# A change to a kernel

A Trainium2 kernel in raw Bass. Each change is traced through the code before it is run; then its result is given, and at the end why.

## The inputs

From the reference program:

~~~python
D_MODEL = 1024
BATCH = 1
SEQ = 256
DEPTH = 2
HEAD_DIM = 64
ATT_HEADS = D_MODEL // 128
ATT_WIDTH = ATT_HEADS * HEAD_DIM
DILATED_CONFIGS = ((128, 1), (512, 4), (2048, 16))
BLOCK = 128
ROPE_THETA = 10000.0
RWKV_HEAD = 64
RWKV_HEADS = D_MODEL // 128
RWKV_WIDTH = RWKV_HEADS * RWKV_HEAD
DECAY_LORA = 64
AAA_LORA = 64
GATE_LORA = 128
RWKV_COLS = 3 * RWKV_WIDTH + DECAY_LORA + AAA_LORA + GATE_LORA
GMLP_CHUNK = 128
GMLP_GROUPS = 8
GMLP_WIDTH = D_MODEL // 2
GMLP_GROUP_DIM = GMLP_WIDTH // GMLP_GROUPS
N_BRANCH = 3
IN_COLS = 3 * ATT_WIDTH + RWKV_COLS + 2 * GMLP_WIDTH + N_BRANCH * D_MODEL
D_FF = 2816
CONV_WIDTH = 3
RMS_EPS = 1e-6
LN_EPS = 1e-5
GN_EPS = 64e-5
N_HEADS = 8
KV_HEADS = 2
GROUP = N_HEADS // KV_HEADS
Q_DIM = N_HEADS * HEAD_DIM
KV_DIM = KV_HEADS * HEAD_DIM
WINDOW = 128
NUM_BUCKETS = 32
MAX_DISTANCE = 128
CONV_DIM = 512
CONV_WIDTH_2 = 31
N_BRANCHES = 2
GATE_DIM = N_BRANCHES * D_MODEL
PLE_DIM = 256
NEG_INF = -1e9
def setup_inputs(seed=0):
    out = dict(first_inputs(seed))
    for name, value in second_inputs(seed + 1).items():
        if name != "x":
            out[name + "_2"] = value
    return out
def setup_inputs(seed=0):
    import zlib
    import numpy as np
    out = dict(_drawn_inputs(seed))
    spreads = {}
    factors = {'norm_mix': 3.244,
     'rwkv_w_up': 8.0,
     'rwkv_a0': 8.0,
     'rwkv_k_k': 6.893,
     'rwkv_k_a': 5.451,
     'rwkv_gn_w': 8.0,
     'rwkv_gn_b': 8.0,
     'gmlp_ln_g': 8.0,
     'gmlp_ln_b': 8.0,
     'gmlp_b_s': 6.561,
     'ffn_conv_b': 8.0,
     'rel_bias_2': 8.0,
     'norm_ffn1_2': 5.476,
     'norm_mix_2': 6.201,
     'q_norm_2': 8.0,
     'k_norm_2': 8.0,
     'sink_2': 8.0,
     'conv_b_2': 12.279,
     'conv_ln_g_2': 20.535,
     'conv_ln_b_2': 20.197,
     'norm_ffn2_2': 6.141,
     'norm_pe_2': 64.0}
    for name, (base, spread) in spreads.items():
        noise = np.random.default_rng([zlib.crc32(name.encode()), seed]).standard_normal(out[name].shape)
        drawn = base * np.exp(spread * noise) if base else spread * noise
        out[name] = __import__('jax').numpy.asarray(drawn.astype(out[name].dtype))
    for name, factor in factors.items():
        out[name] = (out[name] * factor).astype(out[name].dtype)
    return out
~~~

## The kernel

This version passes the check below. Parts that the changes do not touch are left out, as marked.

~~~python
import math
from contextlib import ExitStack
import numpy as np
import concourse.bass as bass
from concourse import mybir
from concourse.alu_op_type import AluOpType as ALU
ACT = mybir.ActivationFunctionType
AX = mybir.AxisListType
F32 = mybir.dt.float32
F32R = mybir.dt.float32r
S = 256
D = 1024
KD = 8
FF = 2816
KF = 22
L = 2
BT = 8
FIRST = 16
CW, CV = 31, 20
STOP = 9
NT1 = 58 * 8 + 24 * 4 + 64 + 44 * 8 + 22 * 8
NT2 = 2 * (44 * 8 + 22 * 8) + 30 * 8 + 32 + 32 + 64 + 64 + 16
NBLK = L * (NT1 + NT2) // BT
NABLK = L * 48 * 8 // BT
CB = BT * 128
RAW, HL, RAWA = 7, 5, 2
U0 = 16512
KB = 1024
I_RWKV = 1536
I_GMLP = I_RWKV + 1792
I_GATE = I_GMLP + 1024
# ... lines 32 to 37 left out
PARG = [("norm_final", 8), ("c", 8)]
def par_columns():
    at, n = {}, 0
    for l in range(L):
        for name, w in PAR1 + PAR2:
            at[name, l] = (n, w)
            n += w
    for name, w in PARG:
        at[name, 0] = (n, w)
        n += w
    return at, n
PARC, NPAR = par_columns()
CST = [("ident", 128), ("bo", 128), ("bom", 128), ("ones", 128), ("one", 1), ("mhalf", 1), ("eps6", 1), ("eps5", 1),
       ("epsg", 1), ("cos", 256), ("sin", 256),
       ("bias1", 256), ("lvl", 7 * 128), ("mk", 256)]
CSTC = {}
# ... lines 54 to 57 left out
NCST = _n
# ... lines 59 to 102 left out
def group_select():
    g = np.zeros((8, 512), np.float32)
    g[np.arange(512) // 64, np.arange(512)] = 1
    return g
class Engine:
    def __init__(self, sem):
        self.sem, self.n, self.todo, self.seen = sem, 0, [], {}
    def op(self, fn, deps=(), inc=True):
        waits = []
        for sem, v in flat(deps):
            if self.seen.get(id(sem), 0) < v:
                self.seen[id(sem)] = v
                waits.append((sem, v))
        if inc:
            self.n += 1
        self.todo.append((waits, fn, self.sem if inc else None))
        return (self.sem, self.n) if inc else None
    def dma(self, out, in_, sem, deps=()):
        waits = []
        for s, v in flat(deps):
            if self.seen.get(id(s), 0) < v:
                self.seen[id(s)] = v
                waits.append((s, v))
        self.todo.append((waits, lambda e: e.dma_start(out, in_), (sem, 16)))
    def emit(self, e):
        for waits, fn, inc in self.todo:
            for sem, v in waits:
                e.wait_ge(sem, v)
            i = fn(e) if fn else None
            if isinstance(inc, tuple):
                i.then_inc(inc[0], 16)
            elif inc is not None:
                i.then_inc(inc, 1)
def flat(d):
    if d is None:
        return []
    if isinstance(d, tuple) and len(d) == 2 and isinstance(d[1], int):
        return [d]
    return [t for x in d for t in flat(x)]
class Free(list):
    def __init__(self, n):
        super().__init__([None] * n)
        self.held = set()
    def __setitem__(self, n, tok):
        super().__setitem__(n, tok)
        self.held.discard(n)
class Ring:
    def __init__(self, aps, ids=None, free=None):
        self.aps, self.i = aps, -1
        self.ids = ids or list(range(len(aps)))
        self.free = Free(len(aps)) if free is None else free
    def left(self):
        return sum(n not in self.free.held for n in self.ids)
    def get(self):
        for _ in self.aps:
            self.i = (self.i + 1) % len(self.aps)
            n = self.ids[self.i]
            if n not in self.free.held:
                break
        assert n not in self.free.held
        self.free.held.add(n)
        return self.aps[self.i], self.free[n], n
def build(nc, T):
    ctx = ExitStack()
    order, aorder = [], []
    with ctx:
        cur = [U0]
        def place(name, cols, dt=F32, at=None, parts=128):
            if at is None:
                at = cur[0]
                cur[0] += -(-cols * 4 // 32) * 32
            return nc.alloc_sbuf_tensor_at(name, [parts, cols], dt, offset=at)
        def sem(name):
            return ctx.enter_context(nc.semaphore(name))
        PE, V, A, G, SP = (Engine(sem(n)) for n in ("s_pe", "s_dve", "s_act", "s_pool", "s_sp"))
# ... lines 178 to 187 left out
        sml = place("sml", 256)
# ... lines 189 to 193 left out
        NU = (229344 - base) // KB
        assert NU >= 107, NU
        ar = place("arena", NU * 256)
        def un(a, n):
            return ar[:, a * 256:(a + n) * 256]
        def alias(name, a, n, dt=F32R):
            return place(name, n * 256, dt, at=base + a * KB)
        lora, wsT, lnb = un(45, 4), un(53, 4), un(61, 4)
        def C(name):
            a, w = CSTC[name]
            return cst[:, a:a + w]
        def P(name, l=0, j=0, n=1):
            a, w = PARC[name, l]
            return par[:, a + j:a + j + n]
        bank = [ctx.enter_context(nc.psum_tensor(f"bank{i}", [128, 512], F32)) for i in range(8)]
        bfree = Free(8)
        def banks(*ids):
            return Ring([bank[i][:, :] for i in ids], list(ids), bfree)
        mainb, wide = banks(0, 1, 3), banks(0, 1, 4, 5, 6, 7)
# ... lines 213 to 219 left out
        def mm(out, l, r, start, stop, deps=(), inc=False):
            return PE.op(lambda e: e.matmul(out, l, r, start=start, stop=stop, skip_group_check=True), deps, inc)
        def tp(out, in_, deps=(), inc=False):
            n = in_.shape[0]
            return PE.op(lambda e: e.transpose(out, in_, C("ident")[0:n, 0:n]), deps, inc)
        def tt(E, out, a, b, op, deps=()):
            return E.op(lambda e: e.tensor_tensor(out, a, b, op), deps)
        def ts(E, out, a, s1, s2, o0, o1=None, deps=()):
            if o1 is None:
                return E.op(lambda e: e.tensor_scalar(out, a, s1, None, o0), deps)
            return E.op(lambda e: e.tensor_scalar(out, a, s1, s2, o0, o1), deps)
        def stt(out, a, s, b, o0, o1, deps=()):
            return V.op(lambda e: e.scalar_tensor_tensor(out=out, in0=a, scalar=s, in1=b, op0=o0, op1=o1), deps)
        def act(out, in_, f, deps=(), bias=None, scale=1.0, acc=None):
            kw = {}
            if bias is not None:
                kw["bias"] = bias
            if acc is not None:
                kw["accum_out"] = acc
            return A.op(lambda e: e.activation(out, in_, f, scale=scale, **kw), deps)
        def cp(E, out, in_, deps=()):
            if E is A:
                return act(out, in_, ACT.Copy, deps)
            return E.op(lambda e: e.tensor_copy(out, in_), deps)
        def rsq(out, v, deps, eps=None):
            t = act(out, v, ACT.Ln, deps, bias=eps)
            return act(out, out, ACT.Exp, t, scale=-0.5)
        def bc(ap, n, shape):
            return ap.unsqueeze(n).broadcast_to(shape)
        MUL, ADD, SUB, MAX = ALU.mult, ALU.add, ALU.subtract, ALU.max
        sides = []
        def tick():
            for s in reversed(list(sides)):
                if next(s, "end") == "end":
                    sides.remove(s)
        def finish(s):
            if s in sides:
                sides.remove(s)
                for _ in s:
                    pass
        def until(cond):
            while not cond():
                yield
        def room(n):
            return until(lambda: gen.left() >= n)
        st = dict(n=0, slow=False, pause=False, dma=0, split=0, hi_free=[None] * HL, raw_free=[None] * RAW, ready={})
        def load_block():
            b = st["dma"]
            if b >= NBLK:
                return
            r = b % RAW
            SP.dma(raw[r][:, :], T["W"][b], s_raw[r], st["raw_free"][r])
            st["dma"] += 1
        def split_block():
            b = st["split"]
            if b < NBLK:
                ld = (s_raw[b % RAW], 16 * (b // RAW + 1))
                st["ready"][b] = (cp(A, hi[b % HL][:, :], raw[b % RAW][:, :], (ld, st["hi_free"][b % HL])),)
            if 0 < b <= NBLK:
                c = b - 1
                r, t1 = c % RAW, st["ready"][c]
                t2 = tt(V, lo[r][:, :], raw[r][:, :], hi[c % HL][:, :].bitcast(F32), SUB,
                        ((s_raw[r], 16 * (c // RAW + 1)), t1))
                st["ready"][c] = (t1, t2)
            st["split"] += 1
        def tile(key, n=1):
            b, i = divmod(st["n"], BT)
            assert i + n <= BT and len(st["ready"][b]) == 2
            order.extend(key if n > 1 else [key])
            st["n"] += n
            cols = slice(i * 128, (i + n) * 128)
            return hi[b % HL][:, cols], lo[b % RAW][:, cols], st["ready"][b], (b if i + n == BT else None)
        def used(b, tok):
            if b is not None:
                st["hi_free"][b % HL] = tok
                st["raw_free"][b % RAW] = tok
                load_block()
                split_block()
                tick()
        def mm3(out, l, r, first, last, deps, inc):
            (l0, l1), (r0, r1) = l, r
            mm(out, l1, r0, first, False, deps)
            mm(out, l0, r0, False, False)
            return mm(out, l0, r1, False, last, (), inc)
        def proj(out, name, l, m, X, deps, nk=KD, inc=True):
            xh, xl, xt = X
            tok = None
            for k in range(nk):
                wh, wl, wt, b = tile((name, l, k, m))
                last = k == nk - 1
                tok = mm3(out, (wh, wl), (xh(k), xl(k)), k == 0, last, (wt, xt[k], deps if k == 0 else ()),
                          (last and inc) or b is not None)
                used(b, tok)
            return tok
# ... lines 314 to 330 left out
        def load_ada():
            b = aq["dma"]
            if b >= NABLK:
                return
            r = b % RAWA
            SP.dma(rada[r][:, :], T["WA"][b], s_ada[r], aq["free"][r])
            aq["dma"] += 1
# ... lines 338 to 412 left out
        def sq_tile(m, dep):
            t = act(sqb[:, m * 256:(m + 1) * 256], xT[:, m * 256:(m + 1) * 256], ACT.Square, (dep, stat["free"]))
            stat["pend"].append((m, t))
# ... lines 416 to 428 left out
        def rstd(dep=()):
            stat_flush()
            t = act(var_t[:, :], statb[:, 0:256], ACT.Sqrt, (stat["tok"], dep, cst0_t), bias=C("eps6"))
            stat["free"] = bfree[3] = t
            return V.op(lambda e: e.reciprocal(rs_t[:, :], var_t[:, :]), (t, dep))
        hdone = dict(pe=None)
        hview = (lambda k: hh[:, k * 256:(k + 1) * 256], lambda k: hl[:, k * 256:(k + 1) * 256])
        def norm(gain, shift, deps, ext=(), r=None):
            if r is None:
                r = rstd((hdone.get("v"), ext))
# ... lines 439 to 454 left out
        LAST = "no norm follows"
        def scaled(gain, view, war):
            return dict(gain=gain, view=view, war=war, toks=[])
        def x_update(m, ps, scalar, deps, nxt=None):
# ... lines 459 to 472 left out
        def out_proj(name, l, X, scalar, nk, deps=(), nxt=None):
            act(sml[:, 192:193], C("one"), ACT.Sqrt, cst_t)
            for p in range(4):
                ps, free, bi = wide.get()
                for j in range(2):
                    tok = proj(ps[:, j * 256:(j + 1) * 256], name, l, 2 * p + j, X, (free, deps), nk)
                stat_flush()
                for j in range(2):
                    t = x_update(2 * p + j, ps[:, j * 256:(j + 1) * 256], scalar(2 * p + j), (tok, deps), nxt)
                wide.free[bi] = t
            hdone["pe"] = tok
            return tok
        for m in range(8):
            sq_tile(m, x_t)
        def load_small(l, deps):
            SP.dma(lora, T["lora"][l], s_lora, deps)
            SP.dma(wsT, T["wsT"][l], s_lora)
            SP.dma(lnb, T["lnb"][l], s_lora)
            SP.dma(bsel[:, 512:640], T["bs"][l], s_lora)
            if l == 0:
                SP.dma(bsel[:, 0:512], T["gsel"], s_lora)
            return (s_lora, 80 if l == 0 else 80 + 64)
        def cb_(a, n, m):
            return un(a, n).rearrange("p (m t) -> p m t", m=m)
# ... lines 497 to 500 left out
        def views(hi_, lo_):
            return (lambda k: hi_[:, k * 256:(k + 1) * 256], lambda k: lo_[:, k * 256:(k + 1) * 256])
# ... lines 503 to 505 left out
        def now():
            return [(E.sem, E.n) for E in (PE, V, A, G)]
        def rwkv(l, zt, lt, out):
# ... lines 509 to 513 left out
            AR = un(29, 8).rearrange("p (q a t) -> p q a t", a=2, t=128)
# ... lines 515 to 518 left out
            lw, gu = lora[:, 0:512], lora[:, 512:1024]
            t_xw = act(za[0:64, :], za[0:64, :], ACT.Tanh, zt[12])
            t_xg = act(zg, zg, ACT.Tanh, zt[13], scale=0.5)
            t_xg = ts(V, zg, zg, 0.5, 0.5, MUL, ADD, t_xg)
            tk = None
            for m in range(4):
                tk = ts(V, kk[:, m * 256:(m + 1) * 256], k[:, m, :], P("rwkv_k_k", l, m), None, MUL, deps=zt[7])
            yield
            t_sq = act(Lc, kk, ACT.Square, tk)
            yield
            for half in range(2):
# ... lines 530 to 534 left out
                for j in range(2):
                    m = 2 * half + j
                    te = act(ld[:, m * 256:(m + 1) * 256], ps[:, j * 256:(j + 1) * 256], ACT.Exp, (tm, par2_t),
                             bias=negw0[:, 4 * l + m:4 * l + m + 1], scale=-1.0)
                gen.free[bi] = te
                ps, free, bi = gen.get()
                for j in range(2):
                    m = 2 * half + j
                    tm = mm(ps[:, j * 256:(j + 1) * 256], lw[64:128, m * 128:(m + 1) * 128], za[64:128, :], True, True,
                            (zt[12], lt, free), inc=True)
                for j in range(2):
                    m = 2 * half + j
                    ta = act(a_[:, m * 256:(m + 1) * 256], ps[:, j * 256:(j + 1) * 256], ACT.Tanh, (tm, par2_t),
                             bias=halfa0[:, 4 * l + m:4 * l + m + 1], scale=0.5)
                gen.free[bi] = ta
                yield
            for half in range(2):
                ps, free, bi = gen.get()
                tm = mm(ps, C("bo"), Lc[:, half * 512:(half + 1) * 512], True, True, (t_sq, free), inc=True)
                t_n = ts(V, Ev[:, half * 512:(half + 1) * 512], ps, 1e-24, None, MAX, deps=tm)
                gen.free[bi] = t_n
            tmL = tm
            t = ts(V, ld, ld, 1e18, None, ALU.min, deps=te)
            yield
            yield
            t = act(ld, ld, ACT.Ln, t, bias=C("one"))
            t_n = act(Ev, Ev, ACT.Ln, t_n)
            t_ld = act(ld, ld, ACT.Exp, t, bias=C("mhalf"), scale=-1.0)
            t_n = act(Ev, Ev, ACT.Exp, t_n, scale=-0.5)
            t_a = ts(V, a_, a_, 0.5, 0.5, MUL, ADD, ta)
            yield
            for half in range(2):
# ... lines 567 to 584 left out
            mid = q8(Lc)[:, :, 63:64]
            t_r = tt(V, q8(Ep), q8(Lc), mid.broadcast_to([128, 8, 128]), SUB, t_L)
            elm = sml[:, 64:68]
            t_el = act(elm.unsqueeze(2), Lc.rearrange("p (m c t) -> p m c t", m=4, c=2)[:, :, 1, 63:64], ACT.Exp, t_L, scale=-1.0)
            t_v = tt(V, Ev, Ep, ld, SUB, (t_r, t_kk))
            yield
            yield
            t_en = act(En, Ep, ACT.Exp, t_r)
            t_ep = act(Ep, Ep, ACT.Exp, (t_v, t_en), scale=-1.0)
            t_ev = act(Ev, Ev, ACT.Exp, t_v, scale=-1.0)
            send = sml[:, 72:76]
            t_se = tt(V, send, q8(Ep)[:, 0:8:2, 127], elm, MUL, (t_ep, t_el))
            yield
            yield from until(lambda: zt[11] and zt[3])
            t_A = stt(AR[:, :, 0, :], q8(kk), -1.0, q8(Ev), MUL, MUL, (t_ev, t_kk))
            t_b = tt(G, kk, kk, a_, MUL, (t_A, t_a))
            nka = sml[:, 193:197]
            t_nka = ts(V, nka, P("rwkv_k_a", l, 0, 4), -1.0, None, MUL, deps=t_v)
            for m in range(4):
                sl = slice(m * 256, (m + 1) * 256)
                t_f = act(ld[:, sl], a_[:, sl], ACT.Identity, (t_a, t_v, t_nka), bias=nka[:, m:m + 1], scale=P("rwkv_k_a", l, m))
            yield
            t_k2 = stt(kT, ld, 1.0, kT, ADD, MUL, (t_f, tk, zt[7]))
            t_R = tt(G, AR[:, :, 1, :], q8(rT), q8(Ep), MUL, (t_ep, zt[:4]))
            t_K = tt(V, Kn, kT, En, MUL, (t_k2, t_en, zt))
            t_B = tt(V, Bn, kk, En, MUL, (t_b, t_en, zt))
            yield
            yield from until(lambda: "ln_done" in out)
            for m in range(4):
                sl = slice(m * 256, (m + 1) * 256)
                t_q = stt(a_[:, sl], r[:, m, :], P("rwkv_r_k", l, m), k[:, m, :], MUL, MUL, (t_k2, t_b, t_f))
            yield
            for half in range(2):
# ... lines 618 to 623 left out
            t_tok = {}
            for name, src, td in (("B", Bn, t_B), ("K", Kn, t_K), ("V", vT, zt[11])):
                for c in range(2 if name == "V" else 1):
                    ps, free, bi = gen.get()
# ... lines 628 to 637 left out
            NB = un(65, 8).rearrange("p (h t) -> p h t", h=8)
            NK = un(73, 8).rearrange("p (h t) -> p h t", h=8)
# ... lines 640 to 650 left out
            for c in range(2):
# ... lines 652 to 671 left out
                for hg in range(2):
                    hs = slice(4 * hg, 4 * hg + 4)
                    N_ = NB[:, hs, 0:128]
# ... lines 675 to 684 left out
                VT = tok["V"][:, c * 512:(c + 1) * 512]
# ... lines 686 to 762 left out
            for half in range(2):
                sl = slice(half * 512, (half + 1) * 512)
                ps, free, bi = gen.get()
                tm = mm(ps, C("bom"), Yt[:, sl], True, True, (Ytok, free), inc=True)
                t_c = tt(V, yc[:, sl], Yt[:, sl], ps, SUB, (tm, war))
                gen.free[bi] = t_c
            t_s = act(y2, yc, ACT.Square, (t_c, war))
            yield
            for half in range(2):
# ... lines 772 to 775 left out
                gen.free[bi] = t_v2
            t_v2 = act(yv, yv, ACT.Exp, t_v2, scale=-0.5)
            yield
            t_y = [tt(V, yc[:, h], yc[:, h], yv[:, h], MUL, t_v2) for h in (slice(0, 512), slice(512, 1024))]
            yield
            t_y1 = [act(y2[:, m * 256:(m + 1) * 256], yc[:, m * 256:(m + 1) * 256], ACT.Identity, (t_y[m // 2], tm),
                        bias=P("rwkv_gn_b", l, m), scale=P("rwkv_gn_w", l, m)) for m in range(4)]
            t_y3 = []
            for h in range(2):
# ... lines 785 to 788 left out
        def attention1(l, qt, vt, out):
# ... lines 790 to 793 left out
            PT = un(14, 6).rearrange("p (h s) -> p h s", h=4)
            nm, rs = sml[:, 80:96], sml[:, 96:112]
            war_s, war_p = out["swap_free"], ()
            for hg in range(2):
# ... lines 798 to 800 left out
                for j in range(4):
# ... lines 802 to 804 left out
                    tm = mm(ps[:, j * 128:(j + 1) * 128], q, k, True, True, (qt, free), inc=(j == 3))
                t0 = stt(S0b, ps.rearrange("p (h s) -> p h s", h=4), 0.125, bc(C("bias1")[:, 128:256], 1, [128, 4, 128]), MUL, ADD,
                         (tm, war_s))
                gen.free[bi] = t0
                for pp in range(2):
                    ps, free, bi = gen.get()
                    for j in range(2):
# ... lines 812 to 814 left out
                        tm = mm(ps[:, j * 256:(j + 1) * 256], q, k, True, True, (qt, free), inc=(j == 1))
                    t1 = stt(S1b[:, 2 * pp:2 * pp + 2, :], ps.rearrange("p (h s) -> p h s", h=2), 0.125,
                             bc(C("bias1"), 1, [128, 2, 256]), MUL, ADD, (tm, war_s))
                    gen.free[bi] = t1
# ... lines 819 to 855 left out
                for pp in range(2):
# ... lines 857 to 864 left out
                    a = cp(A, ysh[po:po + 64, sl], ps[po:po + 64, :], (tm, yfree))
                    v = tt(V, ysl[po:po + 64, sl], ps[po:po + 64, :], ysh[po:po + 64, sl].bitcast(F32), SUB, (a, yfree))
                    gen.free[bi] = (a, v)
                    out["y", hg, pp] = (a, v)
                war_p = tm
                yield
        def need_ada(l, g):
            st["pause"] = False
            while (l, g) not in modt:
                next(modulation)
            return modt[l, g]
        def branch_item(l, n, m, X, Y):
            ps, free, bi = mainb.get()
            hlast = proj(ps[:, 0:256], "w_in", l, ("c", I_GATE + n * D + m * 128), X, free)
            tok = proj(ps[:, 256:512], ("w_branch", n), l, ("c", m * 128), Y, (), nk=4)
            th, tfree, ti = thr.get()
            a = act(th, ps[:, 0:256], ACT.Tanh, (tok, tfree), scale=0.5)
            mg = merged[:, m * 256:(m + 1) * 256]
            t = stt(th, th, 1.0, ps[:, 256:512], ADD, MUL, a)
            mainb.free[bi] = thr.free[ti] = t
            mg_t[m] = thr.free[ti] = tt(V, mg, mg, th, ADD, (t, mg_t[m]))
            return tok, hlast
        thr = Ring([rs_t[:, :], var_t[:, :]])
        merged = un(97, 8)
        mg_t = [None] * 8
        mg_free = [None]
        def merge_split(m, deps, view, toks):
            mg = merged[:, m * 256:(m + 1) * 256]
            a = cp(A, view[0](m), mg, (mg_t[m], deps))
            v = tt(V, view[1](m), mg, view[0](m).bitcast(F32), SUB, (a, deps))
            toks.append((a, v))
        def block1(l, nxt=None):
            if l == 0:
                stat_flush()
            need_ada(l, 0)
            need_ada(l, 1)
            r = rstd() if l == 0 else None
            st["slow"] = False
            dep0 = now()
            if l == 0:
                split_block()
                split_block()
            lt = load_small(l, dep0)
            w3 = wsT.rearrange("p (g i) -> p g i", g=8)
            tw = tt(G, w3, w3, bc(C("mk")[:, 128:256], 1, [128, 8, 128]), MUL, (lt, cst_t))
            gsc = sml[:, 112:120]
            t = stt(gsc, mod[:, l * 48 + 8:l * 48 + 16], 1.0, P("norm_mix", l, 0, 8), ADD, MUL, (modt[l, 1], par_t))
            X = norm(lambda k: gsc[:, k:k + 1], lambda k: mod[:, l * 48 + k:l * 48 + k + 1], (t, modt[l, 0]), dep0, r)
            if l == 0:
                for _ in range(HL - 2):
                    split_block()
            slots = [ar[:, 37 * 256 + i * 514:37 * 256 + (i + 1) * 514].rearrange("p (m t) -> p m t", m=2) for i in range(3)]
            shift = Ring(slots)
            z = cb_(15, 14, 14)
            zt = [None] * 14
            mz = [G.op(lambda e, sl=sl: e.memset(sl[:, :, 0:1], 0.0), dep0) for sl in slots]
            ro, ao = {}, {}
            rw = rwkv(l, zt, lt, ro)
            zc = lambda p: [("w_in", ("c", I_RWKV + (2 * p + j) * 128)) for j in range(2)]
            early = [mainb.get() for _ in range(2)]
            done = proj_many([(ps, free, zc(p)) for p, (ps, free, _) in zip((6, 2), early)], l, X)
            for p in (6, 2, 3, 0, 1, 4, 5):
                if early:
                    (ps, _, bi), tok = early.pop(0), done.pop(0)
                else:
                    ps, free, bi = mainb.get()
                    for j in range(2):
                        tok = proj(ps[:, j * 256:(j + 1) * 256], "w_in", l, ("c", I_RWKV + (2 * p + j) * 128), X, free)
                m = 2 * p
                Pt, pf, pi = shift.get()
                a = act(Pt[:, :, 1:257], ps.rearrange("p (m t) -> p m t", m=2), ACT.Copy, (tok, pf, dep0))
                mainb.free[bi] = a
                t = tt(V, z[:, m:m + 2, :], Pt[:, :, 0:256], Pt[:, :, 1:257], SUB, (a, mz, dep0))
                for j in range(2):
                    zt[m + j] = stt(z[:, m + j, :], z[:, m + j, :], P("rwkv_mu", l, m + j), Pt[:, j, 1:257], MUL, ADD, t)
                shift.free[pi] = zt[m + 1]
                if p == 3:
                    sides.append(rw)
                    st["pause"] = l == 1
            if l == 0:
                bias2_table()
            u, vtk = un(89, 4), un(93, 4)
            tv = proj_tok(l, I_GMLP + 512, X, vtk, ACT.Gelu_apprx_tanh, (dep0, X[2]))
            st6, mv = sml[:, 120:132], sml[:, 132:136]
            def token_norm():
                for c in range(2):
                    b6, ag = st6[:, 6 * c:6 * c + 6], mv[:, 2 * c:2 * c + 2]
                    vv = vtk[:, c * 512:(c + 1) * 512]
                    t = V.op(lambda e, b6=b6, vv=vv: e.bn_stats(b6, vv), tv[c])
                    t = V.op(lambda e, b6=b6, ag=ag: e.bn_aggr(ag, b6), t)
                yield
                var = mv[:, 1:4:2]
                t = act(var, var, ACT.Sqrt, t, bias=C("eps5"))
                yield
                t = V.op(lambda e: e.reciprocal(var, var), t)
                tn = []
                for c in range(2):
                    vv, ag = vtk[:, c * 512:(c + 1) * 512], mv[:, 2 * c:2 * c + 2]
                    tc = ts(V, vv, vv, ag[:, 0:1], ag[:, 1:2], SUB, MUL, t)
                    tc = tt(G, vv, vv, lnb[:, 0:512], MUL, (tc, lt))
                    tn.append(tt(G, vv, vv, lnb[:, 512:1024], ADD, tc))
                ro["ln_done"] = tn
            sides.append(token_norm())
            tu = []
            for p in range(2):
                ps, free, bi = mainb.get()
                for j in range(2):
                    tok = proj(ps[:, j * 256:(j + 1) * 256], "w_in", l, ("c", I_GMLP + (2 * p + j) * 128), X, free)
                tu.append(act(u[:, p * 512:(p + 1) * 512], ps, ACT.Gelu_apprx_tanh, (tok, dep0, X[2])))
                mainb.free[bi] = tu[-1]
            mg_free[0] = (dep0, now() if l == 0 else ())
            def gates(n, p, dst, deps):
                ps, free, bi = mainb.get()
                for j in range(2):
                    tok = proj(ps[:, j * 256:(j + 1) * 256], "w_in", l, ("c", I_GATE + n * D + (2 * p + j) * 128), X, free)
                mainb.free[bi] = t = act(dst[:, p * 512:(p + 1) * 512], ps, ACT.Tanh, (tok, deps), scale=0.5)
                return t, tok
            g2t = [gates(2, 0, merged, mg_free[0])[0]]
            while "ln_done" not in ro:
                tick()
            tn = ro["ln_done"]
# ... lines 986 to 998 left out
            a = cp(A, ysh[:, :], u, (t, dep0))
            v = tt(V, ysl[:, :], u, ysh[:, :].bitcast(F32), SUB, (a, dep0))
            ro["gmlp"] = (a, v, tok)
            Y = (ysX[0], ysX[1], [(a, v)] * 4)
# ... lines 1003 to 1009 left out
            for p in range(4):
                ps, free, bi = mainb.get()
                for j in range(2):
                    tok = proj(ps[:, j * 256:(j + 1) * 256], "w_in", l, ("c", (2 * p + j) * 128), X, free)
# ... lines 1014 to 1019 left out
                v1 = cp(V, sq_[96:128, :], ps[64:96, :], dd)
                mainb.free[bi] = (a0, a1, v1)
                t = tt(V, q2(rawq), q2(rawq), bc(C("cos"), 1, [128, 2, 256]), MUL, a0)
                g = tt(G, q2(sq_), q2(sq_), bc(C("sin"), 1, [128, 2, 256]), MUL, (a1, v1))
                t = tt(V, rawq, rawq, sq_, ADD, (t, g))
                qt.append(t)
                if p % 2:
                    swfree = t
            vt = proj_tok(l, 1024, X, un(20, 4), ACT.Copy, pd)
            ao["swap_free"] = qt
            at = attention1(l, qt, vt, ao)
# ... lines 1031 to 1033 left out
            for p in range(4):
                ps, free, bi = mainb.get()
                for j in range(2):
                    tb = proj(ps[:, j * 256:(j + 1) * 256], ("w_branch", 2), l, ("c", (2 * p + j) * 128), Y, free, nk=4)
                mg = merged[:, p * 512:(p + 1) * 512]
                t = stt(mg, mg, 1.0, ps, ADD, MUL, (tb, g2t[p]))
                mainb.free[bi] = mg_t[2 * p] = mg_t[2 * p + 1] = t
            ao["ys_tok"] = tb
            while "qk_free" not in ao:
# ... lines 1043 to 1048 left out
            Y = (ysX[0], ysX[1], [(ao["y", 0, m // 2], ao["y", 1, m // 2]) for m in range(4)])
# ... lines 1050 to 1054 left out
            for k in range(4):
                sl = slice(k * 256, (k + 1) * 256)
                a = cp(A, ysh[:, sl], y[:, sl], (ty[k // 2], tb))
                toks.append((a, tt(V, ysl[:, sl], y[:, sl], ysh[:, sl].bitcast(F32), SUB, (a, tb))))
            Y = (ysX[0], ysX[1], toks)
            toks = []
            for p in range(4):
# ... lines 1062 to 1064 left out
                g, mg = gr[:, p * 512:(p + 1) * 512], merged[:, p * 512:(p + 1) * 512]
                t = stt(g, g, 1.0, ps, ADD, MUL, (tok, grt[p]))
                wide.free[bi] = t
                mg_t[2 * p] = mg_t[2 * p + 1] = tt(V, mg, mg, g, ADD, (t, mg_t[2 * p], mg_t[2 * p + 1]))
# ... lines 1069 to 1072 left out
            M = (hview[0], hview[1], toks)
            need_ada(l, 2)
            ghalf = sml[:, 136:144]
            t = ts(V, ghalf, mod[:, l * 48 + 16:l * 48 + 24], 0.5, None, MUL, deps=modt[l, 2])
            out_proj("w_out", l, M, lambda m: ghalf[:, m:m + 1], 8, t)
            for g in (3, 4, 5):
                need_ada(l, g)
            dep0 = now()
            t = stt(gsc, mod[:, l * 48 + 32:l * 48 + 40], 1.0, P("norm_ffn", l, 0, 8), ADD, MUL, (modt[l, 4], dep0))
            X = norm(lambda k: gsc[:, k:k + 1], lambda k: mod[:, l * 48 + 24 + k:l * 48 + 25 + k], (t, modt[l, 3]), dep0)
            pads = Ring([ar[:, 97 * 256 + i * 258:97 * 256 + (i + 1) * 258] for i in range(3)])
            tmps = Ring([un(101 + i, 1) for i in range(4)])
            mz = [G.op(lambda e, p=p: e.memset(p[:, 0:2], 0.0), dep0) for p in pads.aps]
            ft = []
            st["slow"] = True
            stage1 = stage2 = None
            def product(m, tm_, ti, ps, bi, t, tok):
                a = act(tm_, tm_, ACT.Gelu_apprx_tanh, t)
                t = tt(V, tm_, tm_, ps[:, 256:512], MUL, (a, tok))
                bfree[bi] = t
                return (m, tm_, ti, t)
            def halves(m, tm_, ti, t):
                hs = slice(m * 256, (m + 1) * 256)
                a = cp(A, acth[:, hs], tm_, (t, dep0))
                v = tt(V, actl[:, hs], tm_, acth[:, hs].bitcast(F32), SUB, (a, dep0))
                tmps.free[ti] = (v, a)
                ft.append((a, v))
# ... lines 1100 to 1102 left out
            for m in range(KF + 2):
# ... lines 1104 to 1113 left out
                if m < KF:
                    pd_, pf, pi = pads.get()
                    a = cp(A, pd_[:, 2:258], ps[:, 0:256], (tok, pf, mz, dep0))
                    tm_, tf, ti = tmps.get()
                    w = lambda j: P("ffn_conv_w", l, j * KF + m)
                    t = ts(V, tm_, pd_[:, 2:258], w(2), P("ffn_conv_b", l, m), MUL, ADD, (a, tf, dep0))
                    t = stt(tm_, pd_[:, 1:257], w(1), tm_, MUL, ADD, (t, mz))
                    t = stt(tm_, pd_[:, 0:256], w(0), tm_, MUL, ADD, t)
                    pads.free[pi] = t
                    stage1 = (m, tm_, ti, ps, bi, t, tok)
                if l == L - 1 and m == 2:
# ... lines 1125 to 1127 left out
            F = (lambda k: acth[:, k * 256:(k + 1) * 256], lambda k: actl[:, k * 256:(k + 1) * 256], ft)
# ... lines 1129 to 1132 left out
        def proj_tok(l, col, X, dst, f, deps, name="w_in"):
            b2 = [mainb.get() for _ in range(2)]
            for k in range(8):
                wh, wl, wt, b = tile([(name, l, k, ("c", col + 128 * i)) for i in range(4)], 4)
# ... lines 1137 to 1142 left out
            for t_ in range(2):
                a = act(dst[:, t_ * 512:(t_ + 1) * 512], b2[t_][0], f, (tok, deps))
                mainb.free[b2[t_][2]] = a
                out.append(a)
            return out
# ... lines 1148 to 1150 left out
        def bias2_table():
            oh, rb, vm, fb = un(97, 2), un(99, 1), un(100, 2), un(102, 2)
            ps, free, bi = gen.get()
            t = mm(ps[0:8, :], rb[0:32, 0:8], oh[0:32, :], True, True, ((s_b2, 48), free), inc=True)
            t = tt(V, fb[0:8, :], ps[0:8, :], vm[0:8, :], ADD, (t, (s_b2, 48)))
            gen.free[bi] = t
            SP.dma(T["scr"], fb[0:8, :], s_sc, t)
            return t
        def bias2_load(dep):
            SP.dma(un(61, 1)[:, 0:128], T["flip"], s_hk, (dep, (s_sc, 16)))
            for t_ in range(2):
                SP.dma(hank[:, :, t_, :], T["hank"][t_], s_hk, dep)
            b2["dep"] = dep
        def bias2_head(h):
            ps, free = adab, aq["bank"]
            t = mm(ps, un(61, 1)[:, 0:128], hank[:, h, :, :].rearrange("p T s -> p (T s)"), True, True,
                   ((s_hk, 48), free), inc=True)
            t = cp(A, bias2[:, h, :, :].rearrange("p T s -> p (T s)"), ps, (t, b2["dep"]))
            aq["bank"] = t
            b2["t"] = t
        def swiglu(l, wi, wo, X, gain, view, war=(), rs=None, mid=None):
            dep0 = now()
            tmps = Ring([un(97 + 2 * i, 2) for i in range(4)])
            two = lambda ap: ap.rearrange("p (j t) -> p j t", j=2)
            ft = []
            stage1 = stage2 = None
            def product(m, tm_, ti, a):
                return (m, tm_, ti, tt(V, tm_[:, 0:256], tm_[:, 0:256], tm_[:, 256:512], MUL, a))
            def halves(m, tm_, ti, t):
                hs = slice(m * 256, (m + 1) * 256)
                a = cp(A, acth[:, hs], tm_[:, 0:256], (t, dep0))
                v = tt(V, actl[:, hs], tm_[:, 0:256], acth[:, hs].bitcast(F32), SUB, (a, dep0))
                tmps.free[ti] = (v, a)
                ft.append((a, v))
# ... lines 1185 to 1208 left out
            F = (lambda k: acth[:, k * 256:(k + 1) * 256], lambda k: actl[:, k * 256:(k + 1) * 256], ft)
# ... lines 1210 to 1212 left out
        def attention2(l, q, kT, Vt, qt, vt, out):
            S_ = un(28, 8).rearrange("p (s T k) -> p s T k", s=4, T=2)
            PT = un(36, 8).rearrange("p (s a t) -> p s a t", s=4, a=2)
            mx, nm, rs, es = sml[:, 144:152], sml[:, 152:160], sml[:, 160:168], sml[:, 168:176]
            v4 = lambda ap: ap.rearrange("p (m T) -> p m T", m=4)
            war_s = war_p = out["dep"]
            for g in range(2):
                for s in range(4):
# ... lines 1221 to 1223 left out
                    for t_ in range(2):
                        tm = mm(ps[:, t_ * 256:(t_ + 1) * 256], q[po:po + 64, m * 256 + t_ * 128:m * 256 + t_ * 128 + 128],
                                kT[po:po + 64, :], True, True, (qt, free), inc=(t_ == 1))
                    ts_ = stt(S_[:, s, :, :], ps.rearrange("p (T k) -> p T k", T=2), 0.125, bias2[:, m + 4 * f, :, :],
                              MUL, ADD, (tm, b2["t"], war_s))
                    gen.free[bi] = ts_
# ... lines 1230 to 1232 left out
                t = tt(V, v4(mx), v4(mx), sk, MAX, t)
                t = ts(V, nm, mx, -1.0, None, MUL, deps=t)
                t2 = tt(V, v4(es), v4(nm), sk, ADD, t)
                yield
# ... lines 1237 to 1257 left out
                for pp in range(2):
# ... lines 1259 to 1265 left out
                    a = cp(A, ysh[po:po + 64, sl], ps[po:po + 64, :], (tm, out["dep"]))
                    v = tt(V, ysl[po:po + 64, sl], ps[po:po + 64, :], ysh[po:po + 64, sl].bitcast(F32), SUB, (a, out["dep"]))
                    gen.free[bi] = (a, v)
                    out["y", g, pp] = (a, v)
                war_p = tm
                yield
        def conv2(l, Cb, ct, out):
            acc, yc, y2 = un(16, 4), un(20, 4), un(24, 4)
            q4 = lambda ap: ap.rearrange("p (m t) -> p m t", m=4)
            tl = [None] * 4
            diag = Ring([un(62, 2)[:, i * 128:(i + 1) * 128] for i in range(4)])
            w = lambda m, j: P("conv_w_2", l, j * 4 + m)
            for pair in (0, 2):
                pc, pfree, pi = gen.get()
                todo = [(m, j) for m in (pair, pair + 1) for j in range(CV, CW)]
                built = []
                def build_diag():
                    m, j = todo.pop(0)
                    dg, df, di = diag.get()
                    built.append((m, j, dg, di, act(dg, C("ident"), ACT.Identity, (df, cst_t, out["dep"]), scale=w(m, j))))
                def tap():
                    m, j, dg, di, t = built.pop(0)
                    diag.free[di] = mm(pc[:, (m - pair) * 256:(m - pair + 1) * 256], dg, Cb[:, m, j:j + 256], j == CV, j == CW - 1,
                                       (t, ct[m], pfree), inc=True)
                    return diag.free[di]
                for j in range(0, CV, 2):
                    for j_ in range(j, min(j + 2, CV)):
                        for m in (pair, pair + 1):
                            o = acc[:, m * 256:(m + 1) * 256]
                            if j_ == 0:
                                tl[m] = ts(V, o, Cb[:, m, 0:256], w(m, 0), P("conv_b_2", l, m), MUL, ADD, (ct[m], out["dep"]))
                            else:
                                tl[m] = stt(o, Cb[:, m, j_:j_ + 256], w(m, j_), o, MUL, ADD, tl[m])
                    while built:
                        tp_ = tap()
# ... lines 1301 to 1309 left out
                o = acc[:, pair * 256:(pair + 2) * 256]
                tl[pair] = tl[pair + 1] = gen.free[pi] = tt(V, o, o, pc, ADD, (tp_, tl[pair], tl[pair + 1]))
            yield
            ps, free, bi = gen.get()
            for m in range(4):
                tm = mm(ps[:, 0:256], C("ones"), acc[:, m * 256:(m + 1) * 256], m == 0, m == 3, (tl[m], free), inc=(m == 3))
            t = stt(q4(yc), bc(ps[:, 0:256], 1, [128, 4, 256]), -2.0, q4(acc), MUL, ADD, (tm, out["dep"]))
            gen.free[bi] = t
            yield
# ... lines 1319 to 1323 left out
            vr = acc[:, 0:256]
            t = act(vr, ps[:, 0:256], ACT.Ln, (tm, t), bias=C("eps5"), scale=2.0)
            gen.free[bi] = t
            t = act(vr, vr, ACT.Exp, t, scale=-0.5)
            yield
            t = tt(V, q4(yc), q4(yc), bc(vr, 1, [128, 4, 256]), MUL, t)
            yield
            t2 = [act(y2[:, m * 256:(m + 1) * 256], yc[:, m * 256:(m + 1) * 256], ACT.Silu, (t, tm),
                      bias=P("conv_ln_b_2", l, m), scale=P("conv_ln_g_2", l, m)) for m in range(4)]
            out["y"] = (y2, t2)
        def mixer2(l, X, gain):
            dep0 = now()
            two = lambda ap: ap.rearrange("p (j t) -> p j t", j=2)
            gated = Ring([un(89, 2), un(91, 2)])
            qr, sq = un(0, 5), un(6, 5)
            Vt = un(5, 1)
            Cb = ar[:, 11 * 256:11 * 256 + 4 * 286].rearrange("p (m t) -> p m t", m=4)
            gA, gC = un(73, 8), un(89, 8)
            mz = G.op(lambda e: e.memset(Cb, 0.0), dep0)
            ct = []
            ao, co = dict(dep=dep0), dict(dep=dep0)
            cv = conv2(l, Cb, ct, co)
            def gate(m, th, ti, t):
                a = act(th[:, 0:256], th[:, 0:256], ACT.Tanh, t)
                t = stt(Cb[:, m, 15:271], th[:, 0:256], 1.0, th[:, 256:512], ADD, MUL, (a, mz))
                gated.free[ti] = t
                ct.append(t)
                if m == 1:
                    sides.append(cv)
            for m in range(4):
                ps, free, bi = mainb.get()
                proj(ps[:, 0:256], "w_in_2", l, ("c", 1280 + m * 128), X, free, inc=False)
                tok = proj(ps[:, 256:512], "w_in_2", l, ("c", 768 + m * 128), X, ())
                if m == 0:
                    r = rstd(dep0)
                    r2 = ts(V, var_t[:, :], rs_t[:, :], 0.5, None, MUL, deps=r)
                th, tf, ti = gated.get()
                t = tt(V, two(th), two(ps), bc(var_t[:, :], 1, [128, 2, 256]), MUL, (tok, tf, r2, dep0))
                mainb.free[bi] = t
                if m:
                    gate(*late)
                late = (m, th, ti, t)
            gate(*late)
            for t_ in range(2):
                tok = mm(adab[:, t_:t_ + 1], rs_t[0:1, t_ * 128:(t_ + 1) * 128], C("one")[0:1, 0:1], True, True,
                         (r, aq["bank"], cst_t), inc=True)
            rcol = sml[:, 176:178]
            t_rc = aq["bank"] = cp(A, rcol, adab[:, 0:2], (tok, dep0))
            tq = []
# ... lines 1373 to 1423 left out
            Y = (ysX[0], ysX[1], [(ao["y", 0, m // 2], ao["y", 1, m // 2]) for m in range(4)])
# ... lines 1425 to 1441 left out
            Y = (ysX[0], ysX[1], toks)
# ... lines 1443 to 1457 left out
            M = (mview[0], mview[1], toks)
# ... lines 1459 to 1461 left out
        def ple_load(l):
            dep0 = now()
            pf = un(62, 2)
            SP.dma(pf, T["p"][l], s_p, dep0)
            pt = (s_p, 16 * (l + 1))
            def split(m):
                if m == KF:
                    a = cp(A, ysh[:, 0:512], pf, (pt, dep0))
                    v = tt(V, ysl[:, 0:512], pf, ysh[:, 0:512].bitcast(F32), SUB, (pt, a, dep0))
                    split.tok = (a, v)
            return split
        def ple(l, X, p_t, nxt):
            dep0 = now()
            Y = (ysX[0], ysX[1], [p_t] * 2)
# ... lines 1476 to 1506 left out
                def mid(m):
                    if m <= 8:
                        k = m - 1
                        x = xT[:, k * 256:(k + 1) * 256]
                        stt(x, x, gain(k), rs_t[:, :], MUL, MUL, (r1, dep))
# ... lines 1512 to 1514 left out
        def second_half(nxt):
            X = (hview[0], hview[1], nxt["toks"])
            for l in range(L):
                fin = rstd_final(lambda k: P("norm_final", 0, k)) if l == 0 else None
                X = swiglu(l, "w_ffn1_in_2", "w_ffn1_out_2", X, lambda k: P("norm_mix_2", l, k), hview, (), fin,
                           (lambda m: fin.mid(m)) if fin else None)
                X = mixer2(l, X, lambda k: P("norm_ffn2_2", l, k))
                split = ple_load(l)
                X = swiglu(l, "w_ffn2_in_2", "w_ffn2_out_2", X, lambda k: P("norm_pe_2", l, k), pview, now(), None, split)
                nxt = scaled(lambda k: P("norm_ffn1_2", l + 1, k), hview, now()) if l < L - 1 else LAST
                ple(l, X, split.tok, nxt)
                if l < L - 1:
                    X = (hview[0], hview[1], nxt["toks"])
# ... lines 1528 to 1549 left out
            def _(e):
                SP.emit(e)
            @block.tensor
            def _(e):
                PE.emit(e)
            @block.vector
            def _(e):
                V.emit(e)
            @block.scalar
            def _(e):
                A.emit(e)
            @block.gpsimd
            def _(e):
                G.emit(e)
# ... lines 1564 to 1593 left out
def features_first(x):
    n = x.shape[1] // 128
    return np.ascontiguousarray(np.asarray(x).T.reshape(n, 128, x.shape[0]).transpose(1, 0, 2).reshape(128, -1))
def program(nc):
    def din(name, shape):
        return nc.dram_tensor(name, list(shape), F32, kind="ExternalInput").ap()
    T = dict(W=din("W", (NBLK, 128, CB)), WA=din("WA", (NABLK, 128, CB)), par=din("par", (128, NPAR)),
# ... lines 1601 to 1604 left out
    T["out"] = nc.dram_tensor("out", [128, 2048], F32, kind="ExternalOutput").ap()
    scr = nc.dram_tensor("scr", [8, 512], F32, kind="Internal").ap()
# ... lines 1607 to 1609 left out
def kernel(**inputs):
# ... lines 1611 to 1620 left out
    arrays = dict(
        W=stream(inputs, order, NBLK), WA=stream(inputs, aorder, NABLK), par=packed_parameters(inputs),
# ... lines 1623 to 1630 left out
~~~

## The check

Each version is built for the chip and then run in the instruction-level simulator with its race detector on. The run must end, and the outputs must be finite and agree with the reference within bounds. A version can fail by a data race, a semaphore race, a deadlock, NaN or inf, wrong values, a read of memory that it has not written, or a refusal by the build. The simulator fills memory that was never written with NaN and refuses most reads of bytes that still belong to an earlier tile.

## Change 1, to the kernel above

~~~diff
--- before.py
+++ after.py
@@ -913,11 +913,10 @@
             if l == 0:
                 for _ in range(HL - 2):
                     split_block()
-            slots = [ar[:, 37 * 256 + i * 514:37 * 256 + (i + 1) * 514].rearrange("p (m t) -> p m t", m=2) for i in range(3)]
-            shift = Ring(slots)
             z = cb_(15, 14, 14)
             zt = [None] * 14
-            mz = [G.op(lambda e, sl=sl: e.memset(sl[:, :, 0:1], 0.0), dep0) for sl in slots]
+            omu = sml[:, 208:222]
+            t_mu = ts(V, omu, P("rwkv_mu", l, 0, 14), -1.0, 1.0, MUL, ADD, dep0)
             ro, ao = {}, {}
             rw = rwkv(l, zt, lt, ro)
             zc = lambda p: [("w_in", ("c", I_RWKV + (2 * p + j) * 128)) for j in range(2)]
@@ -931,13 +930,12 @@
                     for j in range(2):
                         tok = proj(ps[:, j * 256:(j + 1) * 256], "w_in", l, ("c", I_RWKV + (2 * p + j) * 128), X, free)
                 m = 2 * p
-                Pt, pf, pi = shift.get()
-                a = act(Pt[:, :, 1:257], ps.rearrange("p (m t) -> p m t", m=2), ACT.Copy, (tok, pf, dep0))
-                mainb.free[bi] = a
-                t = tt(V, z[:, m:m + 2, :], Pt[:, :, 0:256], Pt[:, :, 1:257], SUB, (a, mz, dep0))
+                a = [act(z[:, m + j, :], ps[:, j * 256:(j + 1) * 256], ACT.Identity, (tok, t_mu, dep0),
+                         scale=omu[:, m + j:m + j + 1]) for j in range(2)]
                 for j in range(2):
-                    zt[m + j] = stt(z[:, m + j, :], z[:, m + j, :], P("rwkv_mu", l, m + j), Pt[:, j, 1:257], MUL, ADD, t)
-                shift.free[pi] = zt[m + 1]
+                    zt[m + j] = stt(z[:, m + j, 1:256], ps[:, j * 256:j * 256 + 255], P("rwkv_mu", l, m + j), z[:, m + j, 1:256],
+                                    MUL, ADD, (a[j], tok, dep0))
+                mainb.free[bi] = zt[m + 1]
                 if p == 3:
                     sides.append(rw)
                     st["pause"] = l == 1
~~~

### Trace

1. The diff, hunk by hunk.
 - Hunk 1 drops three 514-column slots at arena unit 37, the `shift` ring and the GpSimd memsets `mz`. It adds `omu = sml[:, 208:222]`, written by one Vector `ts` from `P("rwkv_mu", l, 0, 14)`.
 - Hunk 2 drops the ScalarE copy into `Pt` and the Vector subtract. Two ScalarE activations now write `z[:, m + j, :]` straight from the PSUM halves. Two Vector `stt` then add the shifted term from PSUM into columns 1:256. The bank is freed by `zt[m + 1]`.

2. Arithmetic. Before: z[t] = mu·(P[t-1] − P[t]) + P[t], with P[-1] = 0 from the memset. After: z[t] = (1 − mu)·P[t], plus mu·P[t-1] for t ≥ 1. `ts(..., -1.0, 1.0, MUL, ADD)` gives 1 − mu. Column 0 gets (1 − mu)·P[0], as before. The two forms agree up to fp32 rounding.

3. Shapes. For p=6, m=12: `ps[:, 0:255]` goes with `z[:, 12, 1:256]`, and `ps[:, 256:511]` with `z[:, 13, 1:256]`, 255 elements each. The last trip, p=5, covers m=10 and 11. The order 6,2,3,0,1,4,5 covers all 14 planes. No read crosses from the j=1 half into the j=0 half.

4. Are the operands legal? Each `stt` has one PSUM tensor input, one SBUF tensor and a [128,1] scalar, so the limit of one PSUM tensor input holds. `out` and `in1` are the same fp32 pattern element for element, so there is no shifted overlap. `scale=omu[:, m + j:m + j + 1]` is a per-partition scale on `ACT.Identity`, which the Trainium skill allows for ACTIVATE.

5. Who writes `omu` before ScalarE reads it? `t_mu` is in each activation's deps. In layer 1 the rewrite carries `dep0 = now()`, which includes ScalarE's count after layer 0's readers. `sml` is 256 columns wide. Printed users are 64:68, 72:76, 80:178, 192 and 193:197, none of them in 208:222. Lines left out could use those columns; none is printed that does.

6. Is the parameter DMA ordered before `t_mu`? `dep0` has no SP or DMA token. The `gsc` operation, earlier on Vector, waits `par_t`. Since `Engine.op` puts waits into the in-order stream, `t_mu` sits behind that wait. Whether `rwkv_mu` belongs to `par_t` or `par2_t` is in left-out lines. The old `stt` also read mu on Vector with no parameter token, but later; the move leaves a small unresolved risk.

7. `z` ordering. ScalarE writes all 256 columns, including column 0. Vector waits `a[j]` before its in-place add, so `zt[m + j]` implies that both writers are done. The consumer `t_xw` waits `zt[12]`; column 0, written only by ScalarE, is covered through `a[0]`. Write-after-read against earlier users of units 15–28 is covered by `dep0` in the activations.

8. Bank release. `mainb.free[bi] = zt[m + 1]` is a count on Vector's one semaphore, incremented once per operation. Reaching that count means that `zt[m]` also finished. `zt[m + 1]` waits `a[1]`, whose ScalarE count lies past `a[0]`. The next projection on the bank therefore follows all four reads. Bank 3, shared with the statistics through `bfree`, gets the same token.

9. Waits removed with `mz`. GpSimd no longer waits `dep0` here, and Vector no longer waits for the memsets. `tw` on GpSimd waits `lt`, whose first DMA waits `dep0`. Later `t_b` waits `(t_A, t_a)` and `token_norm` waits `tc, lt`, both after Vector work that follows `dep0`. Units 37–43 are no longer touched here, and their later rwkv writers descend from `zt`. No hole opens in the printed lines. The use of `tw` after it is made is in lines left out.

10. Do two engines use one PSUM bank at once? For p=6, ScalarE queues a[0] on columns 0:256, then a[1] on columns 256:512. Vector's `zt[12]` reads columns 0:255 after `a[0]` only. While `zt[12]` runs, a[1] can be reading the same bank over all 128 partitions. Nothing orders this pair, and it recurs on all seven trips. The Trainium skill's PSUM page lists ScalarE-read with VectorE-read on one bank and quadrant, disjoint columns included, as a collision on the chip.

11. Would the check object? Both accesses are reads, of disjoint columns, so no value can depend on their order in a memory-level race test; only a bank-level test that counts read pairs would stop. In the printed q/k rotation, `v1 = cp(V, ..., ps[64:96, :], dd)` reads a bank that a0 and a1 also hold, and `mainb.free[bi] = (a0, a1, v1)` lists all three separately. The contents of `dd` are left out, so that pair neither proves nor refutes that such reads are accepted. The other printed ScalarE/Vector pairs on a bank, such as `th` in `branch_item`, are ordered by data. This suspicion stays open.

12. Deadlock. `t_mu` needs only earlier counts. ScalarE needs `tok` and `t_mu`, Vector needs `a[j]`, and PE needs `zt[m + 1]` from an earlier use of the bank. The chain always points backwards. The `early` pair holds two banks of `mainb`'s three, as before, and releases each after its own `zt`.

13. Weighing. Values, initialisation, capacity and semaphore counts all close. The riskiest new access is `zt[m]` reading the bank beside a[1]. Its data order is closed by `(a[j], tok, dep0)` and its release by `mainb.free[bi] = zt[m + 1]`, but the bank overlap of two readers is not closed. If the version fails, that overlap is met first, as a bank conflict. With no write involved, a pass is the likelier forecast, with real doubt.

Verdict before the run: it passes the check (chance of passing: 64 in 100).

### Result

The version failed with a data race.

~~~text
PsumBankConflict: PSUM bank conflict (core 0): DVE READ(bank0) and the earlier Activation READ(bank0) both use PSUM bank 0, partitions 0-31, and nothing orders them: the earlier instruction is Activation instruction #30 and engine DVE is only synchronized with Activation instructions through #29.
Prior Instruction I-25993 : ACT Activation out=[dt.float32@arena_81_set+7168:[[27648, 128], [1, 256]]] in=[dt.float32@bank0_set+256:[[512, 128], [1, 256]], 0, dt.float32@sml_76_set+221:[[256, 128], [1, 1]], 0] func=ActivationFunctionType.Identity  update:S[s_act]++1
Current Instruction I-20740 : DVE TensorScalarPtr wait:S[s_pe]>=28 out=[dt.float32@arena_81_set+6913:[[27648, 128], [1, 255]]] in=[dt.float32@bank0_set:[[512, 128], [1, 255]], dt.float32@par_74_set+68:[[760, 128], [1, 1]], dt.float32@arena_81_set+6913:[[27648, 128], [1, 255]]] op0=AluOpType.mult reverse0=False op1=AluOpType.add reverse1=False apply_transpose=False is_tensor_scalar_addr=False is_scalar_tensor_tensor=True is_tensor_tensor_scan=False negate_second_output=False  update:S[s_dve]++1
~~~

## Trying a fix

Step 10 found this. Activation instruction #30 is `a[1]` (bank0+256, scale sml+221, plane 13). The DVE read is `zt[12]` (arena+6913), which through `a[0]` is synchronized only to #29. Both `stt` operations must wait for both activations.

~~~diff
--- before.py
+++ after.py
@@ -935,5 +935,5 @@
                 for j in range(2):
                     zt[m + j] = stt(z[:, m + j, 1:256], ps[:, j * 256:j * 256 + 255], P("rwkv_mu", l, m + j), z[:, m + j, 1:256],
-                                    MUL, ADD, (a[j], tok, dep0))
+                                    MUL, ADD, (a, tok, dep0))
                 mainb.free[bi] = zt[m + 1]
                 if p == 3:
~~~

`flat` expands the list `a`, so the first `stt` waits for the second activation's count before it touches the bank, on all seven trips. `zt[m + 1]` still releases the bank after all four reads, and no cycle of waits arises because both activations need only earlier work. The remaining risk is a fault hidden so far: a left-out user of `sml[:, 208:222]`, or an ordering that the removed memsets supplied. Passing is much the likelier outcome. Chance of passing: 88 in 100.

The patched version passed the check.

The run confirms the cause and the cure: with `(a, tok, dep0)`, no conflict is reported (the patched version was not run on a chip). In effect only the j=0 `stt` gains a wait, because the j=1 `stt` already followed `a[1]`, whose ScalarE count lies past `a[0]`. The patch gives up only the overlap of `zt[m]` with `a[1]`; the direct evacuation from PSUM stays.

## Why change 1 failed

The deciding rule is on the Trainium skill's PSUM page and in the message: two engines may not use one bank and quadrant at once, reads against reads included, even at disjoint columns. Before the change, one ScalarE copy read the whole bank and Vector then read `Pt` in SBUF.

A chip is at risk too wherever the two reads overlap in time: the same page gives this pairing as `PSUM_COLLISION`, status 1004, with mostly wrong read data.

The trace in hindsight. Step 10 found the exact pair and the rule. Step 11 left it open: it says that no value can depend on the order "in a memory-level race test" and that "only a bank-level test that counts read pairs would stop". Both hold as worded, but the check makes that bank-level test. Step 13 then let "With no write involved" carry the forecast. That inference is the false step, because the rule covers pairs without a write.

The printed code gave no sign that such an overlap is accepted. In `attention1`, `v` reads the same `ps` as `a` and lists `a` in its deps, as `(a, yfree)`; its operand `ysh` needs that wait anyway, so the pair is ordered by data and says nothing about the rule. The q/k rotation is in part in lines left out, and could not weigh against the rule.

Step 8's release holds: `zt[m + 1]` follows `a[1]`, yet it protects only the next user of the bank, not the two readers within the trip. Step 6's doubt about the parameter load did not surface: the patched version keeps the same `t_mu` line and passed.

To carry over. When a change puts accesses of one PSUM bank on two engines, check that each access on one engine is ordered, before or after, against every access of the same bank and quadrant by the other. A wait for the access that produced its own operand does not by itself cover the rest. Disjoint columns and read-only access do not excuse the overlap.
